# A change to a kernel

A Trainium2 kernel in Tile. Each change is traced through the code before it is run; then its result is given, and at the end why.

## The inputs

From the reference program:

~~~python
D_MODEL = 1024
BATCH = 1
SEQ = 1024
DEPTH = 2
GRID_W = 64
CTX_LEN = 256
N_MIXERS = 2
N_RWKV = (DEPTH + 1) // 2
N_ATTN = DEPTH // 2
RWKV_HEAD = 64
RWKV_HEADS = D_MODEL // RWKV_HEAD
DECAY_LORA = 64
AAA_LORA = 64
GATE_LORA = 128
GN_EPS = 64e-5
ATTN_HEAD = 64
ATTN_HEADS = D_MODEL // ATTN_HEAD
KV_HEADS = 4
KV_GROUP = ATTN_HEADS // KV_HEADS
Q_BLOCK = 128
ROPE_THETA = 10000.0
D_FF = 4 * D_MODEL
NORM_EPS = 1e-6
kernel_name = "hybrid_rwkv7_gqa_dit_block"
_drawn_inputs = setup_inputs
def setup_inputs(seed: int = 0) -> dict:
    key = jax.random.key(seed)
    ks = iter(jax.random.split(key, 48))
    D = D_MODEL
    nrm = lambda shape, std: jax.random.normal(next(ks), shape, jnp.float32) * std
    uni = lambda shape, lo, hi: jax.random.uniform(next(ks), shape, jnp.float32, lo, hi)
    qkv_w = (ATTN_HEADS + 2 * KV_HEADS) * ATTN_HEAD
    return {
        "x": nrm((BATCH, SEQ, D), 1.0),
        "c": nrm((BATCH, D), 1.0),
        "ctx": nrm((BATCH, CTX_LEN, D), 1.0),
        "c_ctx": nrm((D,), 1.0),
        "w_mod": nrm((DEPTH, D, 6 * D), 0.5 * D ** -0.5),
        "b_mod": nrm((DEPTH, 6 * D), 0.01),
        "norm_mix": 1.0 + nrm((DEPTH, D), 0.05),
        "norm_mlp": 1.0 + nrm((DEPTH, D), 0.05),
        "mlp_w1": nrm((DEPTH, D, D_FF), D ** -0.5),
        "mlp_w2": nrm((DEPTH, D_FF, D), D_FF ** -0.5),
        "rwkv_mu": uni((N_RWKV, 6, D), 0.0, 1.0),
        "rwkv_wr": nrm((N_RWKV, D, D), D ** -0.5),
        "rwkv_wk": nrm((N_RWKV, D, D), D ** -0.5),
        "rwkv_wv": nrm((N_RWKV, D, D), D ** -0.5),
        "rwkv_wo": nrm((N_RWKV, D, D), D ** -0.5),
        "rwkv_w0": uni((N_RWKV, 2, D), -4.0, 1.0),
        "rwkv_w1": nrm((N_RWKV, 2, D, DECAY_LORA), D ** -0.5),
        "rwkv_w2": nrm((N_RWKV, 2, DECAY_LORA, D), 0.5 * DECAY_LORA ** -0.5),
        "rwkv_a0": nrm((N_RWKV, 2, D), 0.1),
        "rwkv_a1": nrm((N_RWKV, 2, D, AAA_LORA), D ** -0.5),
        "rwkv_a2": nrm((N_RWKV, 2, AAA_LORA, D), 0.5 * AAA_LORA ** -0.5),
        "rwkv_g1": nrm((N_RWKV, D, GATE_LORA), D ** -0.5),
        "rwkv_g2": nrm((N_RWKV, GATE_LORA, D), GATE_LORA ** -0.5),
        "rwkv_k_k": 0.85 + nrm((N_RWKV, D), 0.05),
        "rwkv_k_a": 1.0 + nrm((N_RWKV, D), 0.05),
        "rwkv_r_k": nrm((N_RWKV, RWKV_HEADS, RWKV_HEAD), 0.1),
        "rwkv_ln_w": 1.0 + nrm((N_RWKV, D), 0.05),
        "rwkv_ln_b": nrm((N_RWKV, D), 0.01),
        "attn_wqkv": nrm((N_ATTN, D, qkv_w), D ** -0.5),
        "attn_q_norm": 1.0 + nrm((N_ATTN, ATTN_HEAD), 0.05),
        "attn_k_norm": 1.0 + nrm((N_ATTN, ATTN_HEAD), 0.05),
        "attn_wo": nrm((N_ATTN, ATTN_HEADS * ATTN_HEAD, D), (ATTN_HEADS * ATTN_HEAD) ** -0.5),
        "final_norm": 1.0 + nrm((D,), 0.05),
    }
def setup_inputs(seed=0):
    import zlib
    import numpy as np
    out = dict(_drawn_inputs(seed))
    spreads = {}
    factors = {'ctx': 2.69,
     'norm_mix': 3.235,
     'rwkv_w1': 5.583,
     'rwkv_w2': 5.604,
     'rwkv_a0': 7.787,
     'rwkv_k_k': 200.0,
     'rwkv_k_a': 4.688,
     'rwkv_ln_w': 34.191,
     'rwkv_ln_b': 200.0,
     'attn_q_norm': 48.557,
     'attn_k_norm': 40.773,
     'norm_mlp': 8.0}
    for name, (base, spread) in spreads.items():
        noise = np.random.default_rng([zlib.crc32(name.encode()), seed]).standard_normal(out[name].shape)
        drawn = base * np.exp(spread * noise) if base else spread * noise
        out[name] = __import__('jax').numpy.asarray(drawn.astype(out[name].dtype))
    for name, factor in factors.items():
        out[name] = (out[name] * factor).astype(out[name].dtype)
    return out
~~~

## The kernel

This version passes the check below. Parts that the changes do not touch are left out, as marked.

~~~python
import collections
import itertools
from contextlib import ExitStack
import numpy as np
import concourse.bass as bass
import concourse.tile as tile
from concourse import mybir
F32 = mybir.dt.float32
F32R = mybir.dt.float32r
AF = mybir.ActivationFunctionType
ALU = mybir.AluOpType
AX = mybir.AxisListType
PSUM = bass.MemoryType.PSUM
DRAM = bass.MemoryType.DRAM
D = 1024
KT = 8
NL = 1024
NX = 256
NT = NL + NX
FF = 4096
H = 64
TB = [(0, 512), (512, 512), (1024, 256)]
PB = 256
NC = PB // 32
# ... lines 25 to 32 left out
def layout(i):
# ... lines 34 to 59 left out
    ln = np.asarray(i["rwkv_ln_w"])[0].reshape(4, 2, 2, H)
# ... lines 61 to 100 left out
class K:
    def __init__(self, tc, I, O, ctx, dbg):
        self.tc, self.nc, self.I, self.O, self.ctx, self.dbg = tc, tc.nc, I, O, ctx, dbg
        self.const = ctx.enter_context(tc.tile_pool(name="const", reuse_waits="tile", bufs=1))
        self.dram = ctx.enter_context(tc.tile_pool(name="dram", reuse_waits="tile", bufs=1, space=DRAM))
        self.c, self.S, self.tables = {}, {}, None
# ... lines 107 to 118 left out
    def order(self, late, early):
        self.tc.add_manual_dep(late.ins, early.ins.name, mybir.DependencyInfo(mybir.DependencyClass.NoSync, mybir.DependencyReason.DATA), reason="order")
# ... lines 121 to 151 left out
def mod_part(k, l, c, pool, psum, tag, halves=None):
    nc, W, M = k.nc, 512, 4
    ps = psum.tile([128, 512], F32, name="ps_mod", tag=tag)
    for half in range(2):
        if halves:
            ws = [halves.tile([128, NT], F32, name="wmod", tag=t)[:, :2 * W].rearrange("p (k w) -> p k w", k=2) for t in ("hid_h", "hid_l")]
        else:
            ws = [pool.tile([128, 4, W], F32, name="wmod", tag="wmod")]
# ... lines 160 to 162 left out
        for _ in range(4):
# ... lines 164 to 168 left out
    ps = psum.tile([128, 512], F32, name="ps_mod", tag=tag)
# ... lines 170 to 174 left out
def drain(*gens):
    for g in gens:
        for _ in g:
            pass
def weave(main, n, *tracks):
    state = [[0, *t, *(0, n)[len(t) - 2:]] for t in tracks]
    for i, _ in enumerate(main):
        for t in state:
            while i >= t[3] and t[0] < t[1] * (i + 1 - t[3]) / (t[4] - t[3]):
                t[0] += 1
                next(t[2], None)
    drain(*(t[2] for t in state))
def _chain(gens):
    for g in gens:
        yield from g
# ... lines 190 to 199 left out
    nc.scalar.activation(y, y, AF.Exp, scale=-0.5)
# ... lines 201 to 204 left out
def load_w(k, pools, src, n, eng="gpsimd"):
# ... lines 206 to 217 left out
        ps = psum.tile([128, 512], F32, name="ps_pj", tag=tag)
# ... lines 219 to 229 left out
def project_wide(k, ws, xs, psum, blocks, tag="pj"):
    nc = k.nc
    out = [[(t0, n, psum.tile([128, 512], F32, name="ps_pj", tag=tag)) for t0, n in blocks] for _ in ws]
    for kt in range(KT):
        xh, xl = xs[kt]
        sl = slice(kt * 128, kt * 128 + 128)
        for (hi, lo), parts in zip(ws, out):
# ... lines 237 to 240 left out
def mix(k, h, ct, j, out, t0=0, n=NT, pool=False):
# ... lines 242 to 245 left out
    else:
        nc.scalar.activation(out[:, :n], h[:, t0:t0 + n], AF.Copy, scale=om)
    e = min(t0 + n, NL)
    if t0 < NL:
        rows = lambda a, b: a[:, b:b + e - t0].rearrange("p (r c) -> p r c", c=64)
        kind = ct // 2
        if kind == 0:
            o, i = rows(out, 0)[:, :, 1:], rows(h, t0)[:, :, :63]
        elif kind == 1:
            o, i = rows(out, 0)[:, :, :63], rows(h, t0)[:, :, 1:]
# ... lines 256 to 258 left out
        else:
            b = min(e, NL - 64)
            o, i = out[:, 0:b - t0], h[:, t0 + 64:b + 64]
        nc.vector.scalar_tensor_tensor(o, i, mu, o, ALU.mult, ALU.add)
    if t0 + n > NL:
        if ct < 4:
            o, i = out[:, NL + 1 - t0:NT - t0], h[:, NL:NT - 1]
        else:
            o, i = out[:, NL - t0:NT - 1 - t0], h[:, NL + 1:NT]
        nc.vector.scalar_tensor_tensor(o, i, mu, o, ALU.mult, ALU.add)
class Norm:
# ... lines 270 to 283 left out
    def rstd(self, psum, tag):
        k, nc, e = self.k, self.k.nc, self.blocks[-1][0] + self.blocks[-1][1]
        m, y, t = (self.col[:, j, :e // 128] for j in range(3))
        ps = psum.tile([128, 512], F32, name="ps_n", tag=tag)
# ... lines 288 to 290 left out
        for t0, n in self.blocks:
# ... lines 292 to 295 left out
            nc.scalar.copy(self.acc[:, t0:t0 + n], ps[:, :n])
    def apply(self, ct, x, t0, n, gain, shift, out):
        nc, s = self.k.nc, 0 if t0 < NL else 1
        nc.vector.tensor_tensor(out, x[:, t0:t0 + n], self.acc[:, t0:t0 + n], ALU.mult)
        nc.gpsimd.tensor_scalar(out, out, gain[:, ct, s:s + 1], shift[:, ct, s:s + 1], ALU.mult, ALU.add)
    def apply_split(self, x, gain, shift, xs):
        nc = self.k.nc
        for ct, (hi, lo) in enumerate(xs):
            for b, (t0, n) in enumerate(self.blocks):
                s, sl = int(t0 >= NL), slice(t0, t0 + n)
# ... lines 306 to 309 left out
def rwkv_consts(k):
    k.ctile("PT", [128, KT, 2, 41], pool=k.rc)
    k.ctile("zr", [128, KT, NT // 128, 2], pool=k.rc)
    dt = lambda n, shape: k.dram.tile(shape, F32, name="d_" + n, tag="d_" + n)
    S = k.S
    S["lg1"] = dt("lg1", [128, NT])
    S["h"] = [dt(f"h{ct}", [128, NT]) for ct in range(KT)]
# ... lines 317 to 328 stand in the diff
    k.nc.vector.tensor_tensor(rkb, rk, k.c["bones"][:, 0:128:64].unsqueeze(1).to_broadcast([128, KT, 2]), ALU.mult)
def lora1(k, h, j, nm, xw, wp, pw):
    nc = k.nc
    wl = wp.tile([128, KT, 128], F32, name="wl", tag="wl", bufs=1)
    nc.sync.dma_start(out=wl, in_=k.I[nm])
    for t0, n in TB:
        ps = pw.tile([128, 512], F32, name="ps_lo", tag="pw")
# ... lines 336 to 347 left out
        for hid, own, oth in ((f, slice(0, 64), slice(64, 128)), (b, slice(64, 128), slice(0, 64))):
            nc.scalar.copy(hid[own], t[own, :n])
# ... lines 350 to 352 left out
def phase_a(k, hs, ps, ls, pg):
    tc, nc, S = k.tc, k.nc, k.S
    hp = hs.enter_context(tc.tile_pool(name="hp", reuse_waits="tile", bufs=1, side="right"))
    h = [hp.tile([128, NT], F32, name=f"h{ct}", tag=f"h{ct}") for ct in range(KT)]
    pt = ps.enter_context(tc.tile_pool(name="pt", reuse_waits="tile", bufs=1, space=PSUM))
    with ExitStack() as e2:
        xp = e2.enter_context(tc.tile_pool(name="xp", reuse_waits="tile", bufs=1))
        wp = e2.enter_context(tc.tile_pool(name="wmp", reuse_waits="tile", bufs=2))
        sp = e2.enter_context(tc.tile_pool(name="sqp", reuse_waits="tile", bufs=3))
        x = []
        for ct in range(KT):
            t = xp.tile([128, NT], F32, name=f"x{ct}", tag=f"x{ct}")
            nc.sync.dma_start(out=t, in_=k.I["xt"][ct])
            x.append(t)
        nm = Norm(k, xp, (sp, "n_sq"), TB)
        for ct in range(KT):
            nm.add(ct, x[ct])
        drain(*(mod_part(k, 0, c, wp, pt, "pt") for c in range(4)))
        g0 = mod_gain(k, 0, 1, "norm_mix0", "g_mix0")
        pn = e2.enter_context(tc.tile_pool(name="pn", reuse_waits="tile", bufs=3, space=PSUM))
# ... lines 373 to 379 left out
    pp = ps.enter_context(tc.tile_pool(name="pp", reuse_waits="tile", bufs=4, space=PSUM))
    xw = hs.enter_context(tc.tile_pool(name="xw", reuse_waits="tile", bufs=5, side="right"))
    xh = ls.enter_context(tc.tile_pool(name="xh", reuse_waits="tile", bufs=8))
    w1 = ls.enter_context(tc.tile_pool(name="w1", reuse_waits="tile", bufs=2))
    w2 = ls.enter_context(tc.tile_pool(name="w2", reuse_waits="tile", bufs=3))
    ev = ls.enter_context(tc.tile_pool(name="ev", reuse_waits="tile", bufs=2))
    def mixed(h, kt, j, xw, pool=False):
        a = xh.tile([128, NT], F32R, name="xhi", tag="xhi")
        l = xh.tile([128, NT], F32R, name="xlo", tag="xlo")
        for t0, n in TB:
            t = xw.tile([128, 512], F32, name="xj", tag="xj")
            mix(k, h, kt, j, t, t0, n, pool)
            nc.scalar.copy(a[:, t0:t0 + n], t[:, :n])
# ... lines 393 to 396 left out
    def outputs(nm, wn, xs, kp=None):
        for ct in range(KT):
            wts = [load_w(k, (w1, w2), k.I[wn][ct][:, a * 4:a * 4 + 4].rearrange("p k m -> p (k m)"), 512) for a in range(2)]
            e = []
            for part in project(k, wts, xs, pp, TB[2:] + TB[:2] if nm == "v" else TB, KT, fine=True):
                yield
                if part is None:
                    continue
                t0, n, ps = part
                t = kp.tile([128, 512], F32, name="pj_k", tag="pj_k", bufs=4) if kp else ev.tile([128, 512], F32, name="pj_sb", tag="pj_sb")
                nc.scalar.copy(t[:, :n], ps[:, :n])
                if nm == "v":
                    v_tokens(k, t, ct, t0, n, ev, pt)
                    if t0 == NL:
                        v_rows(k, ct, 32, 40)
                    elif t0 + n == NL:
# ... lines 413 to 416 left out
            if kp:
                kk_norm(k, e, ct, kp, pt)
    def late():
        xs = []
        with tc.tile_pool(name="xw2", reuse_waits="tile", bufs=2) as xw2:
# ... lines 422 to 428 left out
    wm = hs.enter_context(tc.tile_pool(name="wm", reuse_waits="tile", bufs=1, side="right"))
    mods = _chain([mod_part(k, l, c, wm, pg, "g") for l, c in [(0, c) for c in range(4, 12)] + [(1, c) for c in range(4)]])
    lora = lambda j, nm: lora1(k, h, j, nm, xw, xw, k.pw)
    with tc.tile_pool(name="kkp", reuse_waits="tile", bufs=1) as kp:
# ... lines 433 to 439 left out
        ps = pt.tile([128, 512], F32, name="ps_kk", tag="pt")
        nc.tensor.matmul(ps[:, :n], k.c["bones"], sq[:, t0:t0 + n], start=True, stop=True)
        nc.scalar.activation(sq[:, t0:t0 + n], ps[:, :n], AF.Ln, bias=k.c["eps"][:, 1:2])
    nc.scalar.activation(sq, sq, AF.Exp, scale=-0.5)
# ... lines 444 to 452 left out
    ps = pt.tile([128, 4, 128], F32, name="ps_vt", tag="pt")
# ... lines 454 to 463 left out
def first_chunk(d, blk):
    return 0 if blk == 4 else NC + (3 - blk if d else blk) * NC
class Prep:
    def __init__(self, k, wk, ip, pw, pg):
        nc = k.nc
        self.k, self.wk, self.ip, self.pw, self.pg, self.inv = k, wk, ip, pw, pg, iter(())
        for n in ("smask", "gmask"):
            k.cload(n, pool=wk)
    def weights(self, ct):
        k, nc, wk = self.k, self.k.nc, self.wk
        raw = wk.tile([128, 2, 2, 128], F32, name="l2raw", tag="KB", bufs=2)
        nc.sync.dma_start(out=raw, in_=k.I["lo2"][:, :, :, ct * 128:ct * 128 + 128])
        hi = wk.tile([128, 2, 2, 128], F32R, name="l2hi", tag="l2hi")
        lo = wk.tile([128, 2, 2, 128], F32R, name="l2lo", tag="l2lo")
        nc.scalar.copy(hi, raw)
        nc.gpsimd.tensor_tensor(lo, raw, hi.bitcast(F32), ALU.subtract)
        return hi, lo
    def fetch(self, U, ct, blk, u0, d, B):
        B["in"] = self.wk.tile([128, 3, PB], F32, name="ld", tag="ld", bufs=3)
        self.k.nc.sync.dma_start(out=B["in"], in_=self.k.S["in"][ct][:, :, blk * PB:blk * PB + PB])
    def half(self, U, ct, blk, u0, d, B):
        k, nc, S, wk = self.k, self.k.nc, self.k.S, self.wk
        t0, n0 = blk * PB, first_chunk(d, blk)
        at = slice(None) if d == 0 else slice(NC - 1, None, -1)
        ch = lambda a: a.rearrange("p (c t) -> p c t", t=CL)
        pr, ct2 = divmod(ct, 2)
        if d == 0:
            if U["ct"] != ct:
                U["wts"], U["ct"] = self.weights(ct), ct
            B["wts"], B["kd"] = U["wts"], []
        yield
        wts, (rt, kt, kn) = B["wts"], (B["in"][:, j] for j in range(3))
        ps = self.pw.tile([128, 2, PB], F32, name="ps_l2", tag="pw")
        for i in range(2):
            for j in range(2):
                mm = nc.tensor.matmul(ps[:, i, :], wts[j][:, i, d, :], k.c[f"hid_{('lw1', 'la1')[i]}{d}"][:, t0:t0 + PB],
# ... lines 500 to 502 left out
        s = wk.tile([128, NC, 33], F32, name="sgw", tag="sgw", bufs=2)
        nc.gpsimd.memset(s[:, :, 0:1], 0.0)
        nc.scalar.activation(s[:, :, 1:33], ps[:, 0].rearrange("p (c t) -> p c t", t=CL), AF.Tanh, bias=k.c["hw0"][:, d, ct:ct + 1], scale=0.5)
        a = wk.tile([128, PB], F32, name="av", tag="av", bufs=2)
        nc.scalar.activation(a, ps[:, 1], AF.Tanh, bias=k.c["ha0"][:, d, ct:ct + 1], scale=0.5)
        yield
        nc.scalar.activation(s[:, :, 1:33], s[:, :, 1:33], AF.Identity, bias=k.c["eps"][:, 3:4], scale=0.5)
        kd = wk.tile([128, PB], F32, name="kd", tag="kd", bufs=4)
        B["kd"].append(kd)
        nc.scalar.activation(kd, a, AF.Identity, bias=k.c["omhka"][:, 0, ct:ct + 1], scale=k.c["hka"][:, 0, ct:ct + 1])
# ... lines 513 to 518 left out
        PX = wk.tile([128, NC, 33], F32, name="PX", tag="PX", bufs=2)
        nc.scalar.activation(PX, s, AF.Exp, scale=DECAY_C)
        PM = s
        nc.scalar.activation(PM, s, AF.Exp, scale=-DECAY_C)
        yield
        nc.scalar.copy(k.c["PT"][:, ct, d, n0 + 1 - d:n0 + 1 - d + NC], PM[:, at, 32])
        KB = wk.tile([128, NC, 2, CL], F32, name="KB", tag="KB", bufs=2)
        AR = wk.tile([128, NC, 64], F32, name="AR", tag="AR", bufs=2)
# ... lines 527 to 530 left out
        nc.vector.scalar_tensor_tensor(KB[:, at, 1 - ct2], ch(a), -0.5, pi, ALU.mult, ALU.mult)
        yield
        nc.vector.tensor_tensor(AR[:, at, 32:64], ch(rt), pq, ALU.mult)
        nc.vector.tensor_tensor(KB[:, at, ct2], ch(kd), pi, ALU.mult)
        yield
        G = wk.tile([128, NC, 64], F32, name="G", tag=f"G{d}")
        KT_ = wk.tile([128, NC // 2, 2, 32, 2], F32, name="KT", tag=f"KT{d}")
        for c in range(2):
            nc.vector.transpose(KT_[:, :, :, :, c], KB[:, c::2])
        mask = k.c["gmask"].rearrange("p (a b e) -> p a b e", a=2, b=2)[:, ct2, d].unsqueeze(1).to_broadcast([128, NC, 64])
        if "Lr" not in U:
            U["Lr"] = [wk.tile([128, 32, 32], F32, name=f"Lr{e}", tag=f"Lr{e}") for e in range(2)]
        gk = self.pg.tile([128, NC, 64], F32, name="ps_g", tag="g")
        for c in range(NC):
            for h in range(2):
                rows, anti = slice(h * 64, h * 64 + 64), slice(64 - h * 64, 128 - h * 64)
                mm = nc.tensor.matmul(gk[anti, c, :], KB[rows, c].rearrange("p b t -> p (b t)"), AR[rows, c, :], start=True, stop=True,
                                 tile_position=(h * 64, 64 - h * 64))
            if c == NC // 2 - 1:
# ... lines 550 to 554 left out
        for h in range(2):
            q = QUAD[ct2, h] * 32
            nc.scalar.copy(U["Lr"][d][q:q + 32, u0:u0 + NC, :], gk[q:q + 32, :, 0:32])
        yield
        yield
        for t, anti in ((AR, 0), (G, 1)):
            for half in range(2):
                nc.sync.dma_start(out=own_rows(S["ST"], pr, ct2 * 2 + d, n0, half, anti), in_=t[half * 64:half * 64 + 64].rearrange("p (i c) e -> p i (c e)", c=2))
# ... lines 563 to 569 stand in the diff
            nc.gpsimd.tensor_tensor(zs, B["kd"][0], B["kd"][1], ALU.add)
            nc.gpsimd.tensor_tensor(zs, rt, zs, ALU.mult)
            ps = self.pw.tile([128, 2, 2], F32, name="ps_z", tag="pw")
            for b in range(2):
                nc.tensor.matmul(ps[:, b, :], zs[:, b * 128:b * 128 + 128], k.c["rkb"][:, ct], start=True, stop=True)
            nc.scalar.copy(k.c["zr"][:, ct, blk * 2:blk * 2 + 2, :], ps)
        yield
    def invert(self, Lr, dst, engs):
        k, nc, ip = self.k, self.k.nc, self.ip
        M = ip.tile([128, 2, 32, 32], F32, name="Tm", tag="Tm")
        N = [ip.tile([128, 32, 32], F32, name="Tn", tag=f"Tn{d}") for d in range(2)]
# ... lines 581 to 586 left out
        for i in range(31):
            for d in range(2):
                e = getattr(nc, engs[d])
                s = i if d == 0 else 31 - i
                rows, cols = (slice(s + 1, 32), slice(0, s + 1)) if d == 0 else (slice(0, s), slice(s, 32))
                r, w = rows.stop - rows.start, cols.stop - cols.start
                t = ip.tile([128, 256], F32, name="To", tag=f"To{d}")
                o = t[:, :r * w].rearrange("p (a b) -> p a b", b=w)
                e.tensor_tensor(o, M[:, d, rows, s:s + 1].to_broadcast([128, r, w]), N[d][:, s:s + 1, cols].to_broadcast([128, r, w]), ALU.mult)
                e.tensor_tensor(N[d][:, rows, cols], N[d][:, rows, cols], o, ALU.add)
                yield
        out = ip.tile([128, 32, 2, 32], F32, name="TTo", tag="Tm")
# ... lines 599 to 601 left out
        for pr, u0, nch, n0 in dst:
            nc.sync.dma_start(out=granules(k.S["ST"], pr, 8, n0, nch), in_=out[:, u0:u0 + nch].rearrange("p (i c) d j -> p i (c d j)", c=2))
        yield
    def units(self, kinds, eng):
        work = []
        for p in kinds:
            U = {"ct": None}
            if p is None:
                todo = [(ct, 4, (ct // 2 * NC,) * 2) for ct in range(KT)]
                U["dst"] = [(e, e * NC, NC, 0) for e in range(4)]
            else:
                todo = [(p * 2 + e, blk, tuple(first_chunk(d, blk) - NC for d in range(2))) for e in range(2) for blk in range(4)]
                U["dst"] = [(p, 0, 32, NC)]
            for i, (ct, blk, u0) in enumerate(todo):
                B = {}
                for d in range(2):
                    work.append((U, (U, ct, blk, u0[d], d, B), i == len(todo) - 1 and d == 1))
            U["pace"] = 2 * 34 / (2 * len(todo) * PREP_II - 8)
        active, tick, pend = [], 0, 0.0
        self.fetch(*work[0][1])
        while work or active:
            if tick % PREP_II == 0 and work:
                U, args, last = work.pop(0)
                active.append((self.half(*args), U, last))
                if args[4] == 0 and len(work) > 1:
                    self.fetch(*work[1][1])
            tick += 1
            pend += active[-1][1]["pace"]
            while pend >= 1:
                next(self.inv, None)
                pend -= 1
            for a in list(active):
                g, U, last = a
                with self.k.tc.high_priority(offset=1500):
                    more = next(g, 1) is None
                if more:
                    yield
                else:
                    active.remove(a)
                    if last:
                        drain(self.inv)
                        self.inv, pend = self.invert(U["Lr"], U["dst"], (next(eng), next(eng))), 0.0
                        for _ in range(4):
                            next(self.inv)
PREP_II = 5
PREP_PIECES = 80 * 13
INV_PIECES = 68
LEAD = -14
LAG = 6
class Lanes:
    def __init__(self, k, es):
        tc, nc = k.tc, k.nc
        sb = lambda n, b: es.enter_context(tc.tile_pool(name=n, reuse_waits="tile", bufs=b))
        ps = lambda n, b: es.enter_context(tc.tile_pool(name=n, reuse_waits="tile", bufs=b, space=PSUM))
# ... lines 656 to 686 stand in the diff
    def __init__(self, k, L, pr, y):
        self.k, self.L, self.pr, self.y = k, L, pr, y
        self.seen = set()
# ... lines 690 to 696 stand in the diff
        i, c = divmod(s, 2)
# ... lines 698 to 706 stand in the diff
        T = self.T
        xu = L.px.tile([128, 2, 2, 64], F32, name="ps_x", tag="xu")
# ... lines 709 to 715 stand in the diff
            q = QUAD[ct2, h] * 32
            nc.tensor.matmul(xu[q:q + 32, 1, d, :], T[:, d, q // 32, :], X[:, d, :], start=True, stop=True, tile_position=(0, q))
        lo, hi = sorted((2 * gf + c, 2 * gb + 1 - c))
        first = lo not in self.seen
        self.seen |= {lo, hi}
# ... lines 721 to 727 stand in the diff
            i2, c2 = divmod(s + 1, 2)
            pst = L.pss.tile([128, 2, 2, 64], F32, name="ps_s", tag="s")
            for ct2, h, d in units:
                nc.tensor.matmul(pst[h * 64:h * 64 + 64, ct2, d, :], ls[:, h, ln, d, ct2, :, c], sv(h, ct2, d), start=True, stop=True, tile_position=(0, h * 64))
# ... lines 732 to 738 stand in the diff
            q = QUAD[ct2, h] * 32
            L.last = nc.tensor.matmul(psy[q:q + 32, d ^ rev, :], stack(ct2, h, d, 32), sv(h, ct2, d), start=True, stop=True, tile_position=(0, q))
        o = self.y[:, lo:hi + 1:hi - lo, :]
        if first:
            nc.scalar.copy(o, psy)
        else:
            nc.vector.tensor_tensor(o, o, psy, ALU.add)
    def run(self):
        for s in range(self.n):
            if self.pr % 2 and s % 2 == 0 and s // 2 + 1 < len(self.seq):
                self.L.load(self.k, self.pr // 2, s // 2 + 1)
            yield from self.step(s)
            yield
def side_by_side(*gens):
    gens = list(gens)
    while gens:
        for g in list(gens):
            try:
                next(g)
# ... lines 758 to 768 stand in the diff
    def __init__(self, k, pr, y, pool):
        nc = k.nc
        self.k, self.pr, self.y, self.pool = k, pr, y, pool
        self.t = pool.tile([128, 8], F32, name=f"ro_t{pr}", tag=f"ro_t{pr}")
        self.st = pool.tile([128, 3, 40], F32, name=f"ro_st{pr}", tag=f"ro_st{pr}", bufs=1)
    def gates(self):
        for a in range(2):
            for h in range(2):
                q = QUAD[a, h] * 32
                for c in range(4):
                    self.k.nc.vector.tensor_copy(self.st[q:q + 32, 2, c::4], self.k.c["zr"][c * 32:c * 32 + 32, self.pr * 2 + a, :, h])
# ... lines 780 to 783 left out
    def center(self, b, late):
        nc, st = self.k.nc, self.st
        sl, yb = self.block(b)
        nc.vector.tensor_reduce(st[:, 0, sl], yb, AX.X, ALU.add)
        nc.vector.tensor_scalar(st[:, 0, sl], st[:, 0, sl], -1.0 / H, 0.0, ALU.mult, ALU.add)
        yield
        (nc.vector if late else nc.gpsimd).tensor_tensor(yb, yb, self.wide(st[:, 0, sl]), ALU.add)
        yield
        sq = self.pool.tile([128, 8, 64], F32, name="ro_sq", tag="ro_sq")
        if late:
            nc.scalar.activation(sq, yb, AF.Square)
        else:
            nc.gpsimd.tensor_tensor(sq, yb, yb, ALU.mult)
        yield
        nc.vector.tensor_reduce(st[:, 1, sl], sq, AX.X, ALU.add)
        yield
    def scale(self, b, late):
        k, nc, st = self.k, self.k.nc, self.st
        sl, yb = self.block(b)
        rsqrt(k, st[:, 0, sl], st[:, 1, sl], 1.0 / H, k.c["eps"][:, 2:3], st[:, 1, sl], self.t)
        yield
        nc.vector.tensor_tensor(yb, yb, self.wide(st[:, 0, sl]), ALU.mult)
        yield
        (nc.vector if late else nc.gpsimd).tensor_tensor(yb, yb, k.c["lnq"][:, self.pr].unsqueeze(1).to_broadcast([128, 8, 64]), ALU.mult)
        yield
    def bonus(self, b, pool):
        nc = self.k.nc
        sl, yb = self.block(b)
        v = pool.tile([128, 8, 64], F32, name="ro_v", tag="ro_v", bufs=1) if self.pr % 2 else self.pool.tile([128, 8, 64], F32, name="ro_v", tag="ro_sq")
        for a, h in itertools.product(range(2), range(2)):
            q = QUAD[a, h] * 32
            self.sent = nc.sync.dma_start(out=v[q:q + 32], in_=self.k.S["V"][a, h, :, b * 4:b * 4 + 4, :, self.pr].rearrange("s g c e -> s (g c) e"))
        nc.gpsimd.tensor_tensor(v, v, self.wide(self.st[:, 2, sl]), ALU.mult)
        nc.vector.tensor_tensor(yb, yb, v, ALU.add)
    def out(self, b, wk, pw, tag, xs):
        k, nc, pr, y, t0 = self.k, self.k.nc, self.pr, self.y, b * PB
        self.bonus(b, wk)
        yield
        pg = pw.tile([128, 2, PB], F32, name="ps_gt", tag=tag)
        for a in range(2):
            ct = pr * 2 + a
            nc.tensor.matmul(pg[:, a], k.c["lg2"][:, ct * 128:ct * 128 + 128], k.c["hid_lg1"][:, t0:t0 + PB], start=True, stop=True)
        g = wk.tile([128, 2, PB], F32, name="ro_g", tag="ro_g")
        nc.scalar.copy(g, pg)
        ps = pw.tile([128, 8, 64], F32, name="ps_yt", tag=tag)
# ... lines 829 to 833 left out
        for a in range(2):
            ga = g[:, a]
            nc.vector.scalar_tensor_tensor(ch(ga), ps[:, :, 32 - a * 32:64 - a * 32], k.vec("ln_b", pr * 2 + a), ch(ga), ALU.add, ALU.mult)
            hi, lo = (x[:, t0:t0 + PB] for x in xs[pr * 2 + a])
            nc.scalar.copy(hi, ga)
# ... lines 839 to 841 left out
    return [(pool.tile([128, n], F32R, name=f"xh{ct}", tag=f"xh{ct}"), pool.tile([128, n], F32R, name=f"xl{ct}", tag=f"xl{ct}")) for ct in cts]
def phase_ab(k, xstack):
    tc, nc, S = k.tc, k.nc, k.S
    with ExitStack() as es:
        k.rc = es.enter_context(tc.tile_pool(name="rc", reuse_waits="tile", bufs=1))
# ... lines 847 to 854 stand in the diff
                k.ctile(f"hid_{n}{d}", [128, NT], F32R, pool=rsp)
        rproj, vproj = phase_a(k, hs, ps, ls, pg)
# ... lines 857 to 867 stand in the diff
        y = [yp.tile([128, 40, 64], F32, name=f"y{p}", tag=f"y{p}") for p in range(4)]
        ro = [Readout(k, p, y[p], rn) for p in range(4)]
        def early():
            k.cload("lnq", pool=rn)
            k.tables = nc.scalar.preload_act_table_set("natural_log_exp_and_others")
            k.order(k.tables, L.copied)
            yield from _chain([r.gates() for r in ro])
            for r in ro:
                yield from r.center(4, False)
# ... lines 877 to 889 stand in the diff
        x = [xp.tile([128, NT], F32, name=f"xr{ct}", tag=f"xr{ct}") for ct in range(KT)]
        pr = es.enter_context(tc.tile_pool(name="prd", reuse_waits="tile", bufs=2, space=PSUM))
        pp = es.enter_context(tc.tile_pool(name="pp", reuse_waits="tile", bufs=5, space=PSUM))
        rcn = es.enter_context(tc.tile_pool(name="rcn", reuse_waits="tile", bufs=1, side="right"))
        k.cload("lg2", pool=rcn)
        nc.sync.dma_start(out=k.ctile("hid_lg1", [128, NT], pool=rcn), in_=S["lg1"])
        rg = es.enter_context(tc.tile_pool(name="rg", reuse_waits="tile", bufs=2, side="right"))
# ... lines 897 to 903 stand in the diff
        def part(blocks):
            for ct in range(KT):
                wts = [load_w(k, (w1, w2), k.I["wo"][ct][:, a * 4:a * 4 + 4].rearrange("p k m -> p (k m)"), 512) for a in range(2)]
                for t0, n, ps in project(k, wts, xs, pp, blocks, KT):
                    gated(k, 0, 2, ct, t0, n, ps, x[ct])
# ... lines 909 to 918 stand in the diff
            for ct in range(KT):
                for t0, n in TB:
                    t = tmp.tile([128, 512], F32, name="o_db", tag="ro_z")
                    nc.vector.tensor_tensor(t[:, :n], xs[ct][0][:, t0:t0 + n].bitcast(F32), xs[ct][1][:, t0:t0 + n].bitcast(F32), ALU.add)
                    nc.sync.dma_start(out=k.O["o"][ct][:, t0:t0 + n], in_=t[:, :n])
        for ct in range(KT):
            k.dump("x1", ct, x[ct])
    return xs, x, nm, xp
def gated(k, l, which, ct, t0, n, ps, x):
    g = k.c[f"mod{l}"][:, which * 8 + ct, 0 if t0 < NL else 1:][:, 0:1]
# ... lines 929 to 931 left out
def mlp(k, l, ws, xs, x, blocks, pools, norm):
    nc = k.nc
    w1, w2, hp, tmp, pp = pools
    for c in range(8):
        hid = []
        early = []
        for f in range(4):
            if c == 0 and f == 0:
                early = project_wide(k, ws, xs, pp, blocks)
            elif not early:
# ... lines 942 to 944 left out
            for t0, n, ps in early.pop(0) if early else project(k, [wts], xs, pp, blocks, KT):
# ... lines 946 to 949 left out
                nc.scalar.copy(hi[:, t0:t0 + n], q[:, :n])
# ... lines 951 to 965 left out
        for t0, n, ps in project(k, [wts], xs, pp, blocks, KT):
            gated(k, l, 2, ct, t0, n, ps, x[ct])
        norm.add(ct, x[ct])
def dense_pools(k, es):
# ... lines 970 to 973 left out
    pp = es.enter_context(tc.tile_pool(name="pp", reuse_waits="tile", bufs=8, space=PSUM))
    return w1, w2, tmp, hp, pp
def phase_c(k, xs, x, nm, xp):
    tc, nc, S = k.tc, k.nc, k.S
    S["x2"] = [k.dram.tile([128, NL], F32, name=f"d_x2{ct}", tag=f"d_x2{ct}") for ct in range(KT)]
    with ExitStack() as es:
        w1, w2, tmp, hp, pp = dense_pools(k, es)
        nm.tmp = tmp, "m_q"
        ws = first_weights(k, 0)
        nm.rstd(pp, "pj")
        drain(*(mod_part(k, 1, c, tmp, pp, "pj", hp) for c in range(4, 8)))
        nm.apply_split(x, mod_gain(k, 0, 4, "norm_mlp0", "g_mlp0"), k.c["mod0"][:, 24:32, :], xs)
        nm = Norm(k, xp, (tmp, "m_q"), TB)
        mlp(k, 0, ws, xs, x, TB, (w1, w2, hp, tmp, pp), nm)
        for ct in range(KT):
            nc.sync.dma_start(out=S["x2"][ct], in_=x[ct][:, :NL])
            k.dump("x2", ct, x[ct])
        ws = [load_w(k, k.wp, k.I["wqkv"][8 + c].rearrange("p k m -> p (k m)"), KT * 128) for c in range(2)]
        nm.rstd(pp, "pj")
        drain(*(mod_part(k, 1, c, tmp, pp, "pj", hp) for c in range(8, 12)))
        nm.apply_split(x, mod_gain(k, 1, 1, "norm_mix1", "g_mix1"), k.c["mod1"][:, 0:8, :], xs)
    k.xstack.close()
    return ws
def load_q(k, pools, ct):
    nc, S, qs = k.nc, k.S, []
    for e in range(2):
        o = slice(e * 64, e * 64 + 64)
        Q, Q2 = (pools[ct % len(pools)].tile([128, NL], F32R, name=f"{n}{e}", tag=f"{n}{e}") for n in ("Q", "M"))
# ... lines 1002 to 1006 left out
def maxima(k, cts, qs, mp, pmx, psm, line):
    nc, rows = k.nc, iter(())
    def row(ct, e, mc):
        m = mp.tile([128, 8], F32, name="mq", tag="mq")
        line(nc.vector.tensor_reduce(m, mc, AX.X, ALU.max), "v")
        yield
        ps = psm[0].tile([128, 512], F32, name="ps_mt", tag=psm[1])
        line(nc.tensor.matmul(ps[:8, :128], m, k.c["ident"], start=True, stop=True))
        r = mp.tile([8, 128], F32R, name="mr", tag="mr")
        nc.scalar.activation(r, ps[:8, :128], AF.Copy, scale=-1.0)
        nc.sync.dma_start(out=k.S["mr"][ct][e].rearrange("(t q) -> t q", q=128), in_=r.bitcast(F32))
        nc.sync.dma_start(out=qs[ct][e][1][64:65].bitcast(F32), in_=k.S["mr"][ct][e:e + 1])
    for ct, e in itertools.product(cts, range(2)):
# ... lines 1020 to 1033 left out
        rows = row(ct, e, mc)
    drain(rows)
def phase_d(k, ws, xs, kp, qp, mp):
    tc, nc, S = k.tc, k.nc, k.S
    LB = TB[:2]
    for n in ("qh", "ql"):
        S[n] = [k.dram.tile([128, NL], F32, name=f"d_{n}{ct}", tag=f"d_{n}{ct}") for ct in range(KT)]
# ... lines 1041 to 1043 left out
    k.V = kp.tile([128, 10, 256], F32, name="Vat", tag="Vat")
    qk = k.cload("qkn")
    nc.vector.tensor_scalar(qk[:, 0:1], qk[:, 0:1], 0.125, 0.0, ALU.mult, ALU.add)
    with ExitStack() as es:
# ... lines 1048 to 1050 left out
        wk = es.enter_context(tc.tile_pool(name="wk3", reuse_waits="tile", bufs=2))
        pp = es.enter_context(tc.tile_pool(name="pp", reuse_waits="tile", bufs=6, space=PSUM))
        pt = es.enter_context(tc.tile_pool(name="pt", reuse_waits="tile", bufs=2, space=PSUM))
# ... lines 1054 to 1087 left out
        for t in range(10):
            ps = pp.tile([128, 512], F32, name="ps_pv", tag="pj")
            for kt in range(KT):
                hi, lo = wv[kt // 4]
                ws = slice(kt % 4 * 256, kt % 4 * 256 + 256)
# ... lines 1093 to 1095 left out
        for ct in range(KT):
# ... lines 1097 to 1110 left out
            if ct > 1:
                drain(itertools.islice(mx, MXD))
    return qs
def phase_e(k, outs, qs, qp, mp):
    tc, nc, S = k.tc, k.nc, k.S
    with ExitStack() as es:
        ep = es.enter_context(tc.tile_pool(name="ep", reuse_waits="tile", bufs=2))
        qp = (qp, *(es.enter_context(tc.tile_pool(name=f"qp{i}", reuse_waits="tile", bufs=1, side=side)) for i, side in ((1, "right"), (2, "left"))))
        pst = es.enter_context(tc.tile_pool(name="pst", reuse_waits="tile", bufs=2, space=PSUM))
        pmx = es.enter_context(tc.tile_pool(name="pmx", reuse_waits="tile", bufs=2, space=PSUM))
        psm = es.enter_context(tc.tile_pool(name="psm", reuse_waits="tile", bufs=1, space=PSUM))
        pav = es.enter_context(tc.tile_pool(name="pav", reuse_waits="tile", bufs=1, space=PSUM))
# ... lines 1123 to 1127 left out
        def values(u, p, kt, st):
            ct, half = u
            if kt == 0:
                st["av"] = pav.tile([128, 512], F32, name="ps_av", tag="av")
# ... lines 1132 to 1134 left out
            if kt == 9:
                st["o"] = ep.tile([128, 512], F32, name="ao", tag="ao")
# ... lines 1137 to 1157 left out
        units = [(ct, half) for ct in range(KT) for half in range(2)]
        late, done, post, at, sent = collections.deque(), None, iter(()), 0, 0
        mx = maxima(k, range(1, KT), qs, mp, (pmx, "mx"), (psm, "sm"), line)
        for i, (ct, half) in enumerate(units):
            a, sl, st = ct // 2, slice(half * 512, half * 512 + 512), {}
# ... lines 1163 to 1165 left out
            for kt in range(10):
# ... lines 1167 to 1174 left out
                if kt == 0:
                    first = p
                elif kt == 1:
                    st["acc"] = ep.tile([128, 2, 512], F32, name="acc", tag="acc")
# ... lines 1179 to 1195 left out
        drain(divided(*done))
# ... lines 1197 to 1202 left out
def phase_f(k, xs):
    tc, nc, S = k.tc, k.nc, k.S
    LB = TB[:2]
    with ExitStack() as es:
        xp = es.enter_context(tc.tile_pool(name="xres", reuse_waits="tile", bufs=1))
# ... lines 1208 to 1213 left out
        ws = first_weights(k, 1)
# ... lines 1215 to 1223 left out
def build(tc, I, O, dbg=None):
    with ExitStack() as ctx:
        k = K(tc, I, O, ctx, dbg)
        setup(k)
        with ExitStack() as xstack:
            xs, x, nm, xp = phase_ab(k, xstack)
            k.wp = [ctx.enter_context(tc.tile_pool(name=n, reuse_waits="tile", bufs=b)) for n, b in (("w1", 1), ("w2", 2))]
            ws = phase_c(k, xs, x, nm, xp)
            with ExitStack() as es:
                kp = es.enter_context(tc.tile_pool(name="kp", reuse_waits="tile", bufs=1))
# ... lines 1234 to 1237 left out
                xs = parts(xstack.enter_context(tc.tile_pool(name="xs1", reuse_waits="tile", bufs=1, side="right")), range(KT), NL)
                phase_e(k, xs, qs, qp, mp)
            phase_f(k, xs)
def kernel(**inputs):
# ... lines 1242 to 1245 left out
    for name, a in layout(inputs).items():
        arrays[f"in_{name}"] = a
        I[name] = nc.dram_tensor(f"in_{name}", a.shape, mybir.dt.from_np(a.dtype), kind="ExternalInput").ap()
# ... lines 1249 to 1253 left out
~~~

## The check

Each version is built for the chip and then run in the instruction-level simulator with its race detector on. The run must end, and the outputs must be finite and agree with the reference within bounds. A version can fail by a data race, a semaphore race, a deadlock, NaN or inf, wrong values, a read of memory that it has not written, or a refusal by the build. The simulator fills memory that was never written with NaN and refuses most reads of bytes that still belong to an earlier tile. Tile gives a tile its slot at its first write; tiles of one tag take their slots in the order in which the code first writes them, while other ready work may be reordered; a deadlock over slots is found when the kernel is built.

## Change 1, to the kernel above

~~~diff
--- before.py
+++ after.py
@@ -317,12 +317,12 @@
     S["in"] = [dt(f"in{ct}", [128, 3, NT]) for ct in range(KT)]
     S["vn"] = [dt(f"vn{ct}", [NT, 128]) for ct in range(KT)]
     S["V"] = dt("V", [2, 2, 32, 20, 2, 4, 64])
-    S["LS"] = dt("LS", [2, 20, 2, 32, 4, 2, 2, 2, 64])
-    S["ST"] = dt("ST", [128, 2, 20, 2, 9, 2, 64])
+    S["LS"] = [dt(f"LS{g}", [2, 20, 2, 32, 2, 2, 2, 2, 64]) for g in range(2)]
+    S["ST"] = [dt(f"ST{g}", [128, 20, 2, 9, 2, 64]) for g in range(2)]
 def own_rows(st, pr, u, n, half, anti):
     return granules(st, pr, (half ^ anti) * 4 + u, n, NC, slice(half * 64, half * 64 + 64))
 def granules(st, pr, u, n, num, rows=slice(None)):
-    return st[rows, pr // 2, n // 2:(n + num) // 2, pr % 2, u].rearrange("p i c e -> p i (c e)")
+    return st[pr // 2][rows, n // 2:(n + num) // 2, pr % 2, u].rearrange("p i c e -> p i (c e)")
 def head_sums(k):
     rkb = k.ctile("rkb", [128, KT, 2], pool=k.rc)
     rk = k.c["vec"][:, VEC["r_k"][0], :].unsqueeze(2).to_broadcast([128, KT, 2])
@@ -563,7 +563,7 @@
         for h in range(2):
             for f in range(2):
                 p = slice(h * 64 + f * 32, h * 64 + f * 32 + 32)
-                nc.sync.dma_start(out=S["LS"][h, n0 // 2:n0 // 2 + NC // 2, :, :, pr, d, ct2, f].rearrange("i b s e -> s (i b) e"),
+                nc.sync.dma_start(out=S["LS"][pr // 2][h, n0 // 2:n0 // 2 + NC // 2, :, :, pr % 2, d, ct2, f].rearrange("i b s e -> s (i b) e"),
                                   in_=KT_[p].rearrange("p g b e c -> p (g b) (e c)"))
         if d == 1:
             zs = B["kd"][0]
@@ -656,31 +656,34 @@
         vp = sb("vp", 1)
         self.gp, self.xp = sb("gp", 2), sb("xp2", 2)
         self.bp = sb("bp", 1)
-        self.px, self.pss, self.py = ps("px", 3), ps("pss", 2), ps("py", 2)
-        self.SV = [vp.tile([128, 2, 2, 4, 4, 64], F32, name=f"SV{b}", tag=f"SV{b}") for b in range(2)]
-        self.LS = [[vp.tile([128, 2, 2, 2, 2, 64, 2], F32, name=f"LS{lp}{b}", tag=f"LS{lp}{b}") for b in range(2)] for lp in range(2)]
+        self.px, self.pss, self.py = ps("px", 2), ps("pss", 2), ps("py", 1)
+        self.SV = [vp.tile([128, 2, 2, 4, 2, 64], F32, name=f"SV{b}", tag=f"SV{b}") for b in range(2)]
+        self.LS = [vp.tile([128, 2, 2, 2, 2, 64, 2], F32, name=f"LS{b}", tag=f"LS{b}") for b in range(2)]
         for b, a, h in itertools.product(range(2), range(2), range(2)):
             q = QUAD[a, h] * 32
-            (nc.gpsimd if b else nc.vector).memset(self.SV[b][q:q + 32, h, a], 0.0)
-        for h in range(2):
-            nc.vector.memset(self.SV[0][h * 64:h * 64 + 64, h, :, 0:4:3], 0.0)
-        for t in (self.LS[lp][b] for b in range(2) for lp in range(2)):
+            nc.vector.memset(self.SV[b][q:q + 32, h, a], 0.0)
+        for t in self.LS:
             for h in range(2):
                 rows = slice(h * 64, h * 64 + 64)
                 eye = k.c["ident"][rows, rows].unsqueeze(1).unsqueeze(3).to_broadcast([64, 8, 64, 2])
                 nc.scalar.copy(t[rows, h].rearrange("p l d a e c -> p (l d a) e c"), eye)
         self.ST = {}
-    def load(self, k, lp, i):
+    def start(self, k, g):
+        for h in range(2):
+            k.nc.vector.memset(self.SV[0][h * 64:h * 64 + 64, h, :, 0:4:3], 0.0)
+        self.load(k, g, 0)
+    def load(self, k, g, i):
         nc, S = k.nc, k.S
-        ST, LS, SV = self.gp.tile([128, 2, 9, 2, 64], F32, name="ST", tag=f"ST{lp}"), self.LS[lp][i % 2], self.SV[i % 2]
-        self.ST[lp, i] = ST
-        nc.sync.dma_start(out=ST.rearrange("p l u c e -> p (l u c e)"), in_=S["ST"][:, lp, i].rearrange("p l u c e -> p (l u c e)"))
+        ST, LS, SV = self.gp.tile([128, 2, 9, 2, 64], F32, name="ST", tag="ST"), self.LS[i % 2], self.SV[i % 2]
+        self.ST[g, i] = ST
+        nc.sync.dma_start(out=ST.rearrange("p l u c e -> p (l u c e)"), in_=S["ST"][g][:, i].rearrange("p l u c e -> p (l u c e)"))
         for h in range(2):
             anti = slice(64 - h * 64, 128 - h * 64)
-            nc.sync.dma_start(out=LS[anti, h].rearrange("p l d a e c -> p (l d a e c)"), in_=S["LS"][h, i, :, :, lp * 2:lp * 2 + 2].rearrange("b s l d a f e -> (b s) (l d a f e)"))
-        for a, h, d in itertools.product(range(2), range(2), range(2) if lp == 1 else ()):
+            nc.sync.dma_start(out=LS[anti, h].rearrange("p l d a e c -> p (l d a e c)"), in_=S["LS"][g][h, i].rearrange("b s l d a f e -> (b s) (l d a f e)"))
+        for a, h, d in itertools.product(range(2), range(2), range(2)):
             q = (QUAD[a, h] ^ 1) * 32
-            nc.sync.dma_start(out=SV[q:q + 32, h, a, 2 * d:2 * d + 2].rearrange("p c l e -> p (c l e)"), in_=S["V"][a, h, :, Chain.seq[i][d]].rearrange("s c l e -> s (c l e)"))
+            nc.sync.dma_start(out=SV[q:q + 32, h, a, 2 * d:2 * d + 2].rearrange("p c l e -> p c (l e)"),
+                              in_=S["V"][a, h, :, Chain.seq[i][d], :, g * 2:g * 2 + 2].rearrange("s c l e -> s c (l e)"))
 class Chain:
     seq = [(16 + i, 19 - i) for i in range(4)] + [(i, 15 - i) for i in range(16)]
     n = 40
@@ -690,7 +693,7 @@
     def inverses(self, s):
         k, (i, c) = self.k, divmod(s, 2)
         t = self.L.ST[self.pr // 2, i][:, self.pr % 2, 8, c, :].rearrange("p (d j) -> p d j", d=2).unsqueeze(2)
-        self.T = self.L.bp.tile([128, 2, 4, 32], F32, name="T", tag=f"T{self.pr}")
+        self.T = self.L.bp.tile([128, 2, 4, 32], F32, name="T", tag=f"T{self.pr % 2}")
         k.nc.gpsimd.tensor_tensor(self.T, t.to_broadcast([128, 2, 4, 32]), k.c["qmask"].unsqueeze(1).to_broadcast([128, 2, 4, 32]), ALU.mult)
     def step(self, s):
         k, nc, pr, L = self.k, self.k.nc, self.pr, self.L
@@ -698,9 +701,9 @@
         both = lambda c: slice(c, 4 - c, 3 - 2 * c)
         gf, gb = self.seq[i]
         rev, lp, ln = gf > gb, pr // 2, pr % 2
-        ST, ls, SV = L.ST[lp, i], L.LS[lp][i % 2], L.SV[i % 2]
+        ST, ls, SV = L.ST[lp, i], L.LS[i % 2], L.SV[i % 2]
         stack = lambda ct2, h, d, o: ST[:, ln, h * 4 + ct2 * 2 + d, c, o:o + 32]
-        sv = lambda h, ct2, d: SV[:, h, ct2, 2 * d + (c ^ d), pr, :]
+        sv = lambda h, ct2, d: SV[:, h, ct2, 2 * d + (c ^ d), ln, :]
         units = [(ct2, h, d) for d in range(2) for ct2 in range(2) for h in range(2)]
         if s == 0:
             self.inverses(0)
@@ -709,7 +712,7 @@
         for ct2, h, d in units:
             q = QUAD[ct2, h] * 32
             nc.tensor.matmul(xu[q:q + 32, 0, d, :], stack(ct2, h, d, 0), sv(h, ct2, d), start=True, stop=True, tile_position=(0, q))
-        X = L.xp.tile([128, 2, 64], F32, name="X", tag=f"X{pr}")
+        X = L.xp.tile([128, 2, 64], F32, name="X", tag=f"X{ln}")
         L.copied = nc.scalar.copy(X, xu[:, 0])
         yield
         for ct2, h, d in units:
@@ -721,7 +724,7 @@
         for ct2 in range(2):
             for h in range(2):
                 q = QUAD[ct2, h] * 32
-                (nc.vector.tensor_copy if first and ct2 == h == 0 else nc.scalar.copy)(SV[q:q + 32, h, ct2, both(c), pr, :], xu[q:q + 32, 1])
+                (nc.vector.tensor_copy if first and ct2 == h == 0 else nc.scalar.copy)(SV[q:q + 32, h, ct2, both(c), ln, :], xu[q:q + 32, 1])
         yield
         if s + 1 < self.n:
             self.inverses(s + 1)
@@ -732,7 +735,7 @@
             for h in range(2):
                 rows = slice(h * 64, h * 64 + 64)
                 pt = k.c["PT"][rows, pr * 2:pr * 2 + 2, :, s + 1].unsqueeze(3).to_broadcast([64, 2, 2, 64])
-                nc.vector.tensor_tensor(L.SV[i2 % 2][rows, h, :, both(c2), pr, :], pst[rows], pt, ALU.mult)
+                nc.vector.tensor_tensor(L.SV[i2 % 2][rows, h, :, both(c2), ln, :], pst[rows], pt, ALU.mult)
         yield
         psy = L.py.tile([128, 2, 64], F32, name="ps_y", tag="y")
         for ct2, h, d in units:
@@ -758,11 +761,11 @@
                 yield
             except StopIteration:
                 gens.remove(g)
-STAGES = (0, 5, 10, 11)
+STAGES = (0, 2, 4, 5)
 def staggered(gens):
-    for t in range(16 * Chain.n + 16):
+    for t in range(8 * Chain.n + 4):
         for l, g in enumerate(gens):
-            if t >= 4 * l and (t - 4 * l) % 16 in STAGES:
+            if t >= 4 * l and (t - 4 * l) % 8 in STAGES:
                 next(g, None)
         yield
 class Readout:
@@ -847,8 +850,8 @@
         rwkv_consts(k)
         head_sums(k)
         pw = k.pw = es.enter_context(tc.tile_pool(name="pw", reuse_waits="tile", bufs=1, space=PSUM))
-        ips, rs, ws, ls, hs, ps = (ExitStack() for _ in range(6))
-        pg = ps.enter_context(tc.tile_pool(name="pg", reuse_waits="tile", bufs=2, space=PSUM))
+        gs, ips, rs, ws, ls, hs, ps = (ExitStack() for _ in range(7))
+        pg = gs.enter_context(tc.tile_pool(name="pg", reuse_waits="tile", bufs=2, space=PSUM))
         rsp = rs.enter_context(tc.tile_pool(name="rs", reuse_waits="tile", bufs=1, side="right"))
         for n in ("lw1", "la1"):
             for d in range(2):
@@ -857,11 +860,11 @@
         hs.close()
         ip = ips.enter_context(tc.tile_pool(name="ip", reuse_waits="tile", bufs=1, side="right"))
         wk = ws.enter_context(tc.tile_pool(name="wk", reuse_waits="tile", bufs=1, side="right"))
-        prep, eng = Prep(k, wk, ip, pw, pg), iter(['gpsimd', 'gpsimd', 'gpsimd', 'vector', 'gpsimd', 'vector', 'gpsimd', 'vector', 'gpsimd', 'vector'])
+        prep, eng = Prep(k, wk, ip, pw, pg), iter(['gpsimd', 'gpsimd'] + ['gpsimd', 'vector'] * 4)
+        units = prep.units((0, None, 1, 2, 3), eng)
         drain(itertools.islice(rproj, 13))
-        weave(_chain([rproj, vproj]), 6 * KT - 13 + 4 + 6 * KT - LEAD, (PREP_PIECES, prep.units((0, 1, 2, None, 3), eng)))
-        drain(prep.inv)
-        for st in (ps, ls, ws):
+        weave(_chain([rproj, vproj]), 6 * KT - 13 + 4 + 6 * KT, (PREP_PIECES * 3 // 5, itertools.islice(units, PREP_PIECES * 3 // 5)))
+        for st in (ps, ls):
             st.close()
         rn = es.enter_context(tc.tile_pool(name="rn", reuse_waits="tile", bufs=1))
         yp = es.enter_context(tc.tile_pool(name="yp", reuse_waits="tile", bufs=1))
@@ -877,13 +880,19 @@
                 yield from r.scale(4, False)
         with ExitStack() as cs:
             L = Lanes(k, cs)
+            n = 8 * Chain.n + 4
             with tc.issue_after(k.late.ins):
-                for lp in range(2):
-                    L.load(k, lp, 0)
-            middle = _chain([_chain([r.center(b, False), r.scale(b, False)]) for b in (1, 2) for r in ro])
-            weave(staggered([Chain(k, L, p, y[p]).run() for p in range(4)]), 16 * Chain.n + 16, (4 * 4 + 4 * 7, early(), 16 * 5, 16 * 31), (8 * 7, middle, 16 * 33))
-        ips.close()
-        rs.close()
+                L.start(k, 0)
+            weave(staggered([Chain(k, L, p, y[p]).run() for p in (0, 1)]), n, (PREP_PIECES * 2 // 5, units))
+            drain(prep.inv)
+            for st in (ws, ips, rs):
+                st.close()
+            L.start(k, 1)
+            whole = _chain([_chain([r.center(b, False), r.scale(b, False)]) for b in (1, 2, 0, 3) for r in ro[:2]])
+            middle = _chain([_chain([r.center(b, False), r.scale(b, False)]) for b in (1, 2) for r in ro[2:]])
+            weave(staggered([Chain(k, L, p, y[p]).run() for p in (2, 3)]), n, (4 * 4 + 4 * 7, early(), 8 * 5, 8 * 20), (8 * 7, whole, 8 * 20, 8 * 33),
+                  (4 * 7, middle, 8 * 33))
+        gs.close()
         xs = parts(xstack.enter_context(tc.tile_pool(name="xs", reuse_waits="tile", bufs=1, side="right")), range(KT))
         k.xstack = xs_top = xstack.enter_context(ExitStack())
         xp = xs_top.enter_context(tc.tile_pool(name="xres", reuse_waits="tile", bufs=1, side="right"))
@@ -897,7 +906,7 @@
         w1, w2 = (es.enter_context(tc.tile_pool(name=n, reuse_waits="tile", bufs=2)) for n in ("w1", "w2"))
         outs = lambda b: _chain([r.out(b, rg, pr, "ro", xs) for r in ro])
         def ends():
-            for r in ro:
+            for r in ro[2:]:
                 yield from side_by_side(*(r.center(b, True) for b in (0, 3)))
                 yield from side_by_side(*(r.scale(b, True) for b in (0, 3)))
         nm = Norm(k, xp, (rn, "ro_sq"), TB)
@@ -909,10 +918,10 @@
                     yield
                 nm.add(ct, x[ct], blocks)
         end = ends()
-        weave(_chain([outs(b) for b in (4, 1, 2)]), 24, (4 * 14 // 2, end))
+        weave(_chain([outs(b) for b in (4, 1, 2)]), 24, (2 * 14 // 2, end))
         for ct in range(KT):
             k.order(nc.sync.dma_start(out=x[ct], in_=k.I["xt"][ct]), ro[ct % 4].sent)
-        weave(part([(NL, NX), (PB, 2 * PB)]), 16, (4 * 14 // 2, end, 0, 8), (16, _chain([outs(0), outs(3)]), 8))
+        weave(part([(NL, NX), (PB, 2 * PB)]), 16, (2 * 14 // 2, end, 0, 8), (16, _chain([outs(0), outs(3)]), 8))
         drain(part([(0, PB), (3 * PB, PB)]))
         tmp = rg
         if k.dbg and "o" in k.O:
~~~

### Trace

1. Hunks in order.
   - DRAM `S["LS"]` and `S["ST"]` become lists of two per-group tensors. `granules` and the LS store index `[pr // 2]` and `pr % 2`.
   - `Lanes`: PSUM becomes px 2, pss 2, py 1. SV is [128,2,2,4,2,64] ×2 and LS ×2. `start(g)` re-zeroes state planes of SV[0] and loads granule 0. ST has one tag `ST` (bufs 2).
   - `Chain`: T and X tags by `pr % 2`, SV indexed by `ln`.
   - `staggered`: period 8, STAGES (0,2,4,5).
   - `phase_ab`: pg moves to stack `gs`. Prep order becomes (0, None, 1, 2, 3). The first weave takes `islice(units, 624)`. `drain(prep.inv)` and the closing of ws before the chains go. Group 0 chains run beside the rest of `units`; then drain, close, `start(1)`, group 1.
   - Readout: `whole`, `middle`, and `ends` over `ro[2:]`.

2. DRAM shapes. `S["LS"][g][h, i]` leaves b s l d a f e = 2,32,2,2,2,2,64. This becomes 64 rows × 1024, and the tile half `LS[anti, h]` is 2·2·2·64·2 = 1024. The ST load is 2·9·2·64 = 2304 on both sides. The V slice has c, l = 2,2, giving `p c (l e)` = 32 × 2 × 128 on both sides. The shapes agree.

3. PSUM during group 0: pw 1, pg 2, px 2, pss 2, py 1 = 8 banks of 2 KiB. `ps` (pt, pp) is closed before Lanes opens. In group 1 pg and pw remain, still 8. `gs.close()` precedes pr (2) and pp (5), which with pw make 8. This fits.

4. SBUF with wk, ip and rs still open: SV 16 KiB, LS 16 KiB, ST 18 KiB, X and T about 4 KiB, y 40 KiB, ip about 18 KiB, hid 20 KiB, wk near 49 KiB. The sum is near 181 KiB plus constants and rn. The Trainium skill's SBUF page gives about 208 KiB usable. Not all constants are printed, but the margin is wide.

5. State planes. Chain step 0 reads SV[0] planes 0 and 3 (forward c=0 gives plane 0, backward c^d=1 gives plane 3). `start` zeroes `0:4:3` on the h rows for both groups. V rows come from `load`, u rows from the copy in the step. The remaining quadrant of zeros from the constructor is never overwritten. Nothing is left unwritten here.

6. Readout timing in group 1. Block 1 holds groups 4 to 7. They are finished in both directions at i = 15, s = 31, so chain 3's last stage is t = 4 + 8·31 + 5 = 257. `middle` starts at 264. Context ends at s = 7, t = 65; `early` starts at 40 and at t = 65 has issued about 10 of its 44 pieces. Its first 16 are budgeted for gates (`4*4`). Group 0 readout begins after all its chains. These orders hold.

7. Question: are group 0's DRAM inputs written, in program order, before `load(0, i)` reads them? Before the change, `weave` drained all of `units` and `drain(prep.inv)` followed, so every store preceded every load. Now only 624 pieces precede `L.start(k, 0)`.

8. `units`: 5 entries × 16 halves = 80 halves. `PREP_PIECES = 80 * 13` budgets 13 yields per half. Eight yields are visible in `half`; others lie in left-out lines, so 13 rests on that constant. A half starts each 5 ticks, and half i finishes at tick 5i + 13. Pair 1 is the third entry, halves 32 to 47, so half 47 finishes at tick 248. At tick 247 the count is 48·13 + 8 + 3 = 635, so 624 is reached near tick 243. When the first weave ends, half 47 is still active and pair 1's `invert` does not exist yet.

9. Context inverses: half 31 finishes at tick 168. Four pieces run at once, and the other 64 at pace 68/72 per tick take 68 ticks, so the store is issued near tick 236. Thus granules 0 to 3 of both pairs are ready before tick 243. Pair 0's inverse comes earlier, at the latest by `drain(self.inv)` at the end of the None entry. `load(0, 0)` to `load(0, 3)` are served.

10. Pair 1's inverse: `invert(...)` is created at tick 248 with `U["dst"] = [(p, 0, 32, NC)]`. Its only DMA to `granules(k.S["ST"], pr, 8, n0, nch)` comes after all 62 update pieces. It writes chunks 8 to 39, granules 4 to 19, slot u = 8. After four pieces, 64 more at 0.944 per tick put the store near tick 316. The forced drain at the end of pair 2's entry is at tick 328.

11. The reader. Chain 1 runs `self.L.load(self.k, self.pr // 2, s // 2 + 1)` at even s. Granule 4 is loaded at s = 6, which is t = 4 + 48 = 52. The second weave gives prep 416·53/324 = 68 pieces by then. At 13/5 = 2.6 pieces per tick that is 26 ticks, near tick 269. The DMA `S["ST"][g][:, i]` takes all nine slots of both pairs, slot 8 of pair 1 included. That store comes some 47 ticks, about 122 pieces, later (t near 146).

12. Could scheduling rescue it? Tile derives dependencies from traced order. A read traced first yields a write-after-read edge, so the later store is held behind the load. Those bytes are in a DRAM tile with bufs 1, written nowhere else. Half 47's own ST and LS stores for granules 4 to 7 are about 11 pieces away and do land before t = 52. Only the inverse slot is missing. Granules 5 to about 9 repeat the fault.

13. Sensitivity: with 12 yields per half, 624 falls near tick 262 and the load near tick 290, against a store at 315, still early. With 11 the two roughly meet; with 10 or fewer the store comes first. The left-out yields matter, but the constant says 13.

14. Consequence: the unwritten slot goes into L.ST, then `inverses(8)` multiplies it by `qmask` into T for pair 1. That is NaN fill spreading through xu and SV. The order is fixed, so it is no race and no deadlock.

15. Remaining place: `L.start(k, 1)` follows `drain(prep.inv)` and the drained `units`, so group 1's loads see all their stores.

16. Forecast: the expected failure is the read of never-written `S["ST"][0]` granule 4, slot 8, pair 1. On the printed piece counts it is certain on every schedule. NaN would be its later trace. The doubt is the unseen yields in `half`.

Verdict before the run: it reads memory that it has not written, or goes out of bounds (chance of passing: 27 in 100).

### Result

The version produced NaN or inf.

~~~text
NonfiniteError: d_ST0_137 has 16384 nan elements, 5.555555555555555%
~~~

## Trying a fix

Steps 8 to 12 found it. In `d_ST0_137`, 16384 is 128 partitions times the 128 elements of one slot, and 5.555 percent is one slot in the eighteen that `load` reads. That fits slot 8 of pair 1, whose inverse `islice` leaves untraced at `L.start(k, 0)`.

~~~diff
--- before.py
+++ after.py
@@ -468,4 +468,5 @@
         nc = k.nc
         self.k, self.wk, self.ip, self.pw, self.pg, self.inv = k, wk, ip, pw, pg, iter(())
+        self.ended = 0
         for n in ("smask", "gmask"):
             k.cload(n, pool=wk)
@@ -642,4 +643,5 @@
                         drain(self.inv)
                         self.inv, pend = self.invert(U["Lr"], U["dst"], (next(eng), next(eng))), 0.0
+                        self.ended += 1
                         for _ in range(4):
                             next(self.inv)
@@ -865,4 +867,6 @@
         drain(itertools.islice(rproj, 13))
         weave(_chain([rproj, vproj]), 6 * KT - 13 + 4 + 6 * KT, (PREP_PIECES * 3 // 5, itertools.islice(units, PREP_PIECES * 3 // 5)))
+        drain(itertools.takewhile(lambda _: prep.ended < 3, units))
+        drain(prep.inv)
         for st in (ps, ls):
             st.close()
~~~

The counter reaches 3 when the halves of pairs 0 and 1 and the context have ended, whatever their yield count. Draining `prep.inv` then traces pair 1's store before any group 0 load. `takewhile` consumes a yielded piece whose work is already traced, so none is lost; pairs 2 and 3 still run beside group 0. No tile or pool is added. The SBUF total with `wk` and `ip` open, and slot order between both tracks, remain untested by the first run. Chance of passing: 77 in 100.

The patched version passed the check.

The run confirms that closing pair 1's inverse before group 0 starts cures the fault; the patched version was not run on a chip. The printed message did not name slot or pair, and the pass does not isolate them. The rest of that `invert` is now traced before the chains, although granules 0 to 3 do not need it. Such a drain could instead stand in `Chain.run` before granule 4 is loaded; that form was not run. The sentence before the run that calls the SBUF total and the slot order untested is too strong: the first version had reached the simulator, so the build had already accepted its SBUF total and found no deadlock over slots.

## Why change 1 failed

The deciding rule is Tile's, not the chip's: dependencies follow traced order, so a load traced before the store cannot wait for it. Before the change, the first weave drained all of `units` and `drain(prep.inv)` followed, ahead of every load. A chip would be harmed too: the load would take whatever bytes DRAM held.

The trace in hindsight. Steps 8 to 12 decided it. One count is false: step 11, "416·53/324 = 68 pieces by then". The main generator advances before the track, so only indices 0 to 51 have run: 416·52/324 = 66.8, that is 67 pieces. The load still falls near tick 269.

One sentence of step 5 is also false: the constructor zeroes `SV[b][q:q + 32, h, a]`, which are the u rows that the copy in `step` overwrites, so no quadrant keeps those zeros. Its conclusion that nothing there is left unwritten still holds.

The failure showed in the load's source, before the spread that step 14 describes. The verdict's cause holds, but its kind does not match the result: the check reported the unwritten bytes as NaN, the fill of memory never written, so the NaN was not the later trace that step 16 expected. It fits step 8's 13 yields per half, which rested on `PREP_PIECES = 80 * 13` and left-out lines; step 10's store tick also rested on the left-out lines of `invert`. The patched version waits on `prep.ended`, so its order depends on neither count. Step 4's space sum was partly estimated, and the build accepted it.

To carry over. When a producer generator is split so that its tail runs beside the consumer, make sure that the last store each load needs is traced before that load, including a paced store at the end such as slot 8 of `S["ST"]`. Either count pieces to both places, or drain the producer up to a mark such as `prep.ended` and then drain its paced tail, here `prep.inv`.
